# A change to a kernel

A Trainium2 kernel in raw Bass. Each change is traced through the code before it is run; then its result is given, and at the end why.

## The inputs

From the reference program:

~~~python
D_MODEL = 1024
BATCH = 1
SEQ = 512
DEPTH = 1
DEC_BATCH = 1
DEC_SEQ = 512
PAST_LEN = 128
GRID_W = 64
ROPE_THETA = 10000.0
Q_BLOCK = 128
RMS_EPS = 1e-6
GQA_HEADS = 8
GQA_KV_HEADS = 2
GQA_HEAD_DIM = 64
MLA_HEADS = 8
MLA_Q_LORA = 256
MLA_KV_LORA = 128
MLA_NOPE = 64
MLA_ROPE = 32
MLA_V = 64
D_GQA_OUT = GQA_HEADS * GQA_HEAD_DIM
D_MLA_OUT = MLA_HEADS * MLA_V
D_MIX = D_GQA_OUT + D_MLA_OUT
IN_SPLITS = (
    GQA_HEADS * GQA_HEAD_DIM,
    GQA_KV_HEADS * GQA_HEAD_DIM,
    GQA_KV_HEADS * GQA_HEAD_DIM,
    MLA_Q_LORA,
    MLA_KV_LORA,
    MLA_ROPE,
)
D_IN = sum(IN_SPLITS)
N_EXPERTS = 16
CAPACITY_FACTOR = 2
D_FF_EXPERT = 1024
kernel_name = "hybrid_gqa_mla_ec_moe_encoder"
_drawn_inputs = setup_inputs
def setup_inputs(seed: int = 0) -> dict:
    key = jax.random.key(seed)
    ks = jax.random.split(key, 24)
    f32 = jnp.float32
    def nrm(k, shape, fan_in):
        return jax.random.normal(k, shape, f32) * (fan_in ** -0.5)
    def gain(k, n):
        return 1.0 + 0.02 * jax.random.normal(k, (n,), f32)
    return {
        'x_prompt': jax.random.normal(ks[0], (BATCH, SEQ, D_MODEL), f32),
        'x_sample': jax.random.normal(ks[1], (DEC_BATCH, DEC_SEQ, D_MODEL), f32),
        'norm_attn': gain(ks[2], D_MODEL),
        'w_in': nrm(ks[3], (D_MODEL, D_IN), D_MODEL),
        'gqa_q_norm': gain(ks[4], GQA_HEAD_DIM),
        'gqa_k_norm': gain(ks[5], GQA_HEAD_DIM),
        'mla_q_a_norm': gain(ks[6], MLA_Q_LORA),
        'mla_w_uq': nrm(ks[7], (MLA_Q_LORA, MLA_HEADS * (MLA_NOPE + MLA_ROPE)), MLA_Q_LORA),
        'mla_q_nope_norm': gain(ks[8], MLA_NOPE),
        'mla_q_pe_norm': gain(ks[9], MLA_ROPE),
        'mla_kv_a_norm': gain(ks[10], MLA_KV_LORA),
        'mla_w_ukv': nrm(ks[11], (MLA_KV_LORA, MLA_HEADS * (MLA_NOPE + MLA_V)), MLA_KV_LORA),
        'mla_k_nope_norm': gain(ks[12], MLA_NOPE),
        'mla_k_pe_norm': gain(ks[13], MLA_ROPE),
        'out_norm_a': gain(ks[14], D_GQA_OUT),
        'out_norm_b': gain(ks[15], D_MLA_OUT),
        'w_o': nrm(ks[16], (D_MIX, D_MODEL), D_MIX),
        'norm_ffn': gain(ks[17], D_MODEL),
        'w_router': nrm(ks[18], (D_MODEL, N_EXPERTS), D_MODEL),
        'w_gate': nrm(ks[19], (N_EXPERTS, D_MODEL, D_FF_EXPERT), D_MODEL),
        'w_up': nrm(ks[20], (N_EXPERTS, D_MODEL, D_FF_EXPERT), D_MODEL),
        'w_down': nrm(ks[21], (N_EXPERTS, D_FF_EXPERT, D_MODEL), D_FF_EXPERT),
    }
def setup_inputs(seed=0):
    import zlib
    import numpy as np
    out = dict(_drawn_inputs(seed))
    spreads = {}
    factors = {'gqa_q_norm': 4.338,
     'gqa_k_norm': 3.893,
     'mla_q_a_norm': 3.763,
     'mla_q_nope_norm': 4.543,
     'mla_q_pe_norm': 6.606,
     'mla_k_nope_norm': 4.623,
     'mla_k_pe_norm': 7.026,
     'out_norm_a': 4.165,
     'out_norm_b': 4.308,
     'norm_ffn': 4.272}
    for name, (base, spread) in spreads.items():
        noise = np.random.default_rng([zlib.crc32(name.encode()), seed]).standard_normal(out[name].shape)
        drawn = base * np.exp(spread * noise) if base else spread * noise
        out[name] = __import__('jax').numpy.asarray(drawn.astype(out[name].dtype))
    for name, factor in factors.items():
        out[name] = (out[name] * factor).astype(out[name].dtype)
    return out
~~~

## The kernel

This version passes the check below. Parts that the changes do not touch are left out, as marked.

~~~python
from contextlib import ExitStack
import numpy as np
import concourse.bass as bass
from concourse import mybir
F32 = mybir.dt.float32
F32R = mybir.dt.float32r
U32 = mybir.dt.uint32
ALU = mybir.AluOpType
ACT = mybir.ActivationFunctionType
AX = mybir.AxisListType
P = 128
BANK = 512
EPS = 1e-6
SETS, SEQ, D = 2, 512, 1024
GRID_W, ROPE_THETA = 64, 10000.0
TS = SEQ // P
T = SETS * TS
KD = D // P
QH, KVH, HD = 8, 2, 64
MH, Q_LORA, KV_LORA, NOPE, PE_D, VD = 8, 256, 128, 64, 32, 64
QK = NOPE + PE_D
C_K = QH * HD
C_V = C_K + KVH * HD
C_CQ = C_V + KVH * HD
# ... lines 25 to 32 left out
EXPERTS, FF = 16, 1024
CAP = 2 * SEQ // EXPERTS
# ... lines 35 to 68 left out
class Steps:
    def __init__(self, engine, sem):
        self.engine, self.sem, self.n = engine, sem, 0
    def did(self, instruction):
        instruction.then_inc(self.sem, 1)
        self.n += 1
    def wait(self):
        self.engine.wait_ge(self.sem, self.n)
def build(nc, a, out):
# ... lines 78 to 81 left out
    h2_dram = nc.dram_tensor("h2", [T * P, D], F32).ap()
    h2_rows = h2_dram.rearrange("(t p) d -> t p d", p=P)
    with ExitStack() as ctx:
        sb = lambda name, shape, dt=F32: ctx.enter_context(nc.sbuf_tensor(name, shape, dt))
        ps = ctx.enter_context(nc.psum_tensor("ps", [P, 8, BANK], F32))
# ... lines 87 to 89 left out
        k["ident"] = sb("ident", [P, P])
# ... lines 91 to 99 left out
        k["gates"] = sb("gates", [EXPERTS, SETS * CAP])
        k["idx8"] = sb("idx8", [EXPERTS, SETS * CAP], U32)
# ... lines 102 to 176 left out
        wo["h2"] = [om3(f"h2_{i}", [P, D]) for i in range(2)]
        wo["gffn"] = om3("gffn", [P, D])
        wo["sq"] = om3("sqo", [P, D])
        wo["wr"] = om3("wr", [P, KD, EXPERTS])
        wo["small"] = om3("smallo", [P, 128])
        assert om3.at <= weights_at, (om3.at - weights_at)
# ... lines 183 to 185 left out
        assert mm.at <= temps_at
# ... lines 187 to 189 left out
        moe["xe"] = mm("xe", [P, D])
# ... lines 191 to 196 left out
        moe["y"] = mm("y", [P, D])
        moe["gT"] = mm("gT", [P, EXPERTS])
        moe["idxf"] = mm("idxf", [EXPERTS, SETS * CAP])
        moe["idxT"] = mm("idxT", [P, EXPERTS], U32)
        moe["take"] = mm("take", [P, 1], U32)
        moe["give"] = mm("give", [P, 1], U32)
        assert mm.at <= end, (mm.at, end)
# ... lines 204 to 211 left out
def project(nc, s, a, x_dram, k, tp, w, pj, q_rows, kv_rows, w_raw, uq_raw, ukv_raw, ps, banks, o_stored):
    first = s == 0
    x, xhi, xlo, chi, clo, sq, ra, small = (tp[n] for n in ("x", "xhi", "xlo", "chi", "clo", "sq", "ra", "small"))
    ssx, rx = small[:, 0:TS], small[:, TS:2 * TS]
    ssa, rsa = small[:, 8:8 + STATS], small[:, 24:24 + STATS]
    ssk, rsk = small[:, 40:40 + MH], small[:, 48:48 + MH]
    ssb, rsb = small[:, 56:56 + 2 * MH], small[:, 72:72 + 2 * MH]
# ... lines 219 to 222 left out
    with Phase(nc, s) as phase:
# ... lines 224 to 238 left out
        with nc.Block() as block:
            @block.sync
            def _(sp):
                sp.dma_start(x[0][:], x_dram[TS * s]).then_inc(x_loaded[0], 16)
                if first:
                    sp.wait_ge(rows_set, 1)
                    for row, name, n in ((G_ATTN, "norm_attn", D), (G_QA, "mla_q_a_norm", Q_LORA),
                                         (G_KVA, "mla_kv_a_norm", KV_LORA), (G_OUT, "out_norm_a", C_K),
                                         (G_OUT + C_K // P, "out_norm_b", MH * VD)):
# ... lines 248 to 260 left out
            def _(pool):
                steps = Steps(pool, psteps)
                if first:
# ... lines 264 to 266 left out
                    at = 0
                    for name, n in (("gqa_q_norm", HD), ("gqa_k_norm", HD), ("mla_q_pe_norm", PE_D), ("mla_k_pe_norm", PE_D)):
                        pool.dma_start(tp["gb"][:, at:at + n], a[name].partition_broadcast(P)).then_inc(tables_loaded, 16)
                        at += n
                    steps.did(pool.memset(k["minus_half"][:], -0.5))
                    steps.did(pool.memset(k["ident"][:], 0.0))
                    steps.wait()
                    pool.affine_select(out=k["ident"][:], in_=k["ident"][:], compare_op=ALU.not_equal, fill=1.0,
                                       base=0, pattern=[[-1, P]], channel_multiplier=1).then_inc(ident_ready, 1)
                    pool.wait_ge(const_loaded, 16)
                def inverse_root(dst, src, done):
                    steps.did(pool.tensor_scalar(src, src, 1.0, EPS, ALU.mult, ALU.add))
                    steps.wait()
                    pool.tensor_tensor(dst, src, k["minus_half"][:, 0:src.shape[1]], ALU.pow).then_inc(done, 1)
                def mean(src, at):
                    steps.did(pool.tensor_tensor(src, src, k["invn"][:, at:at + src.shape[1]], ALU.mult))
                    steps.wait()
                def x_norm(t):
                    pool.wait_ge(ssx_done, t + 1)
                    steps.did(pool.tensor_scalar(ssx[:, t:t + 1], ssx[:, t:t + 1], 1.0 / D, EPS, ALU.mult, ALU.add))
                    steps.wait()
# ... lines 288 to 290 left out
                for t in range(TS + 2):
                    if t >= 2:
                        pool.wait_ge(stat_k, t - 1)
                        mean(ssk, 0)
                        inverse_root(rsk, ssk, rk_done)
                        pool.wait_ge(stat_b, t - 1)
                        mean(ssb, STATS)
                        inverse_root(rsb, ssb, rb_done)
                    if t < TS:
                        pool.wait_ge(stat_a, t + 1)
                        mean(ssa, 0)
                        inverse_root(rsa, ssa, ra_done)
# ... lines 303 to 305 left out
            def _(pe):
                if first:
                    pe.wait_ge(ident_ready, 1)
                    pe.wait_ge(gains_loaded, 7 * 16)
                    pe.transpose(ps[:, 5, 0:G_ROWS], tp["grow"][:], k["ident"][0:G_ROWS, 0:G_ROWS]).then_inc(gt_ready, 1)
                def x_transposes(t):
# ... lines 312 to 314 left out
                    for b in range(2):
                        for i in range(4):
                            c = 4 * b + i
                            last = pe.transpose(xt_ps[b][:, i * P:(i + 1) * P], x[t % 2][:, c * P:(c + 1) * P], k["ident"][:])
                        last.then_inc(xt_ready, 1)
                x_transposes(0)
                x_transposes(1)
                for t in range(TS + 2):
                    if t >= 2:
# ... lines 324 to 327 left out
                        for n in range(2):
                            cols = slice(n * BANK, (n + 1) * BANK)
                            pe.matmul(u_ps[:, cols], chi[:, 2, :], w["ukvhi"][:, cols], start=True, stop=False)
                            pe.matmul(u_ps[:, cols], chi[:, 2, :], w["ukvlo"][:, cols], start=False, stop=False)
                            last = pe.matmul(u_ps[:, cols], clo[:, 2, :], w["ukvhi"][:, cols], start=False, stop=True)
                        last.then_inc(ukv_done, 1)
                    if t < TS:
                        if t:
                            pe.wait_ge(pj_done, 2 * t)
                        for c in range(KD):
# ... lines 338 to 340 left out
                            for lhs, rhs in ((xhi[t % 2], "whi"), (xhi[t % 2], "wlo"), (xlo[t % 2], "whi")):
                                for lo, up in chunks:
                                    last = pe.matmul(pj_ps[:, lo:up], lhs[:, c, :], w[rhs][:, c, lo:up],
                                                     start=(c == 0 and rhs == "whi" and lhs is xhi[t % 2]),
                                                     stop=(c == KD - 1 and lhs is xlo[t % 2]))
                        last.then_inc(proj_done, 1)
                    if 1 <= t <= TS:
# ... lines 348 to 353 left out
                        for i in range(3):
                            last = pe.transpose(c_ps[:, i * P:(i + 1) * P], pj[:, u, C_CQ + i * P:C_CQ + (i + 1) * P], k["ident"][:])
                        last.then_inc(ct_ready, 1)
                    if t + 2 < TS:
                        x_transposes(t + 2)
                    if 1 <= t <= TS:
# ... lines 360 to 365 left out
                        for n in range(2):
                            dst = u_ps[:, n * BANK:n * BANK + half]
                            for i in range(2):
                                for lhs, rhs in ((chi, "uqhi"), (chi, "uqlo"), (clo, "uqhi")):
                                    last = pe.matmul(dst, lhs[:, i, :], w[rhs][:, i, n * half:(n + 1) * half],
                                                     start=(i == 0 and rhs == "uqhi" and lhs is chi), stop=(i == 1 and lhs is clo))
                        last.then_inc(uq_done, 1)
            @block.scalar
            def _(act):
# ... lines 375 to 385 left out
                def x_high(t):
# ... lines 387 to 398 left out
                    act.activation(sq[:, 0:D], x[t % 2][:], ACT.Square, accum_out=ssx[:, t:t + 1]).then_inc(ssx_done, 1)
# ... lines 400 to 403 left out
                for t in range(TS + 2):
# ... lines 405 to 415 left out
                    if t < TS:
# ... lines 417 to 427 left out
                        act.activation(sq[:], pj_ps, ACT.Square, scale=rx[:, t:t + 1]).then_inc(pj_done, 1)
# ... lines 429 to 436 left out
            def _(dve):
# ... lines 438 to 440 left out
                def rotate(rows_ap, heads, rot, tab_ap, tmp):
# ... lines 442 to 444 left out
                    for b in range(2):
                        for i in range(2):
                            steps.did(dve.tensor_tensor(tv[:, :, i, b, :], v[:, :, i, 1 - b, :],
                                                        sin[:, i, b, :].unsqueeze(1).to_broadcast([P, heads, rot // 4]), ALU.mult))
                    steps.wait()
                    steps.did(dve.tensor_tensor(rows_ap, rows_ap, tab_ap[:, 0, :].unsqueeze(1).to_broadcast([P, heads, rot]), ALU.mult))
                    steps.wait()
                    return dve.tensor_tensor(rows_ap, rows_ap, tmp.rearrange("p (h c) -> p h c", h=heads), ALU.add)
                def split_weights():
                    for i in range(KD):
                        dve.wait_ge(whi_done, i + 1)
                        dve.scalar_tensor_tensor(out=w["wlo"][:, i, :], in0=w_raw[:, i, :], scalar=k["gcol"][:, G_ATTN + i:G_ATTN + i + 1],
                                                 in1=w["whi"][:, i, :].bitcast(F32), op0=ALU.mult, op1=ALU.subtract).then_inc(wlo_done, 1)
                    for i in range(2):
                        dve.wait_ge(whi_done, KD + 1 + i)
                        dve.scalar_tensor_tensor(out=w["uqlo"][:, i, :], in0=uq_raw[:, i, :], scalar=k["gcol"][:, G_QA + i:G_QA + i + 1],
                                                 in1=w["uqhi"][:, i, :].bitcast(F32), op0=ALU.mult, op1=ALU.subtract).then_inc(wlo_done, 1)
                    dve.wait_ge(whi_done, KD + 3)
                    dve.scalar_tensor_tensor(out=w["ukvlo"][:], in0=ukv_raw[:], scalar=k["gcol"][:, G_KVA:G_KVA + 1],
                                             in1=w["ukvhi"][:].bitcast(F32), op0=ALU.mult, op1=ALU.subtract).then_inc(wlo_done, 1)
                def tables():
                    dve.wait_ge(tables_loaded, 5 * 16)
                    at = 0
                    for name, rot, c0 in (("gq", HD, 0), ("gk", HD, 0), ("gqp", PE_D, 2 * HD), ("gkp", PE_D, 2 * HD)):
                        g = tp["gb"][:, at:at + rot]
                        gv = g.rearrange("p (a b q) -> p a b q", a=2, b=2)
                        at += rot
                        cos, sin = k["tab"][:, :, c0:c0 + rot], k["tab"][:, :, c0 + rot:c0 + 2 * rot]
                        steps.did(dve.tensor_tensor(k[name][:, :, 0, :], cos, g.unsqueeze(1).to_broadcast([P, TS, rot]), ALU.mult))
                        sv = sin.rearrange("p i (a b q) -> p i a b q", a=2, b=2)
                        ov = k[name][:, :, 1, :].rearrange("p i (a b q) -> p i a b q", a=2, b=2)
                        for i in range(2):
                            for b in range(2):
                                steps.did(dve.tensor_tensor(ov[:, :, i, b, :], sv[:, :, i, b, :],
                                                            gv[:, i, 1 - b, :].unsqueeze(1).to_broadcast([P, TS, rot // 4]), ALU.mult))
                    steps.wait()
                if first:
# ... lines 482 to 484 left out
                    dve.tensor_scalar(k["gcol"][:, G_QN:G_QN + 1], k["gcol"][:, G_QN:G_QN + 1], float(QK) ** -0.5, None,
                                      ALU.mult).then_inc(gcol_ready, 1)
                def x_low(t):
                    for b in range(2):
                        dve.wait_ge(xhi_done, 2 * t + b + 1)
                        cols = slice(4 * b, 4 * b + 4)
                        dve.tensor_tensor(xlo[t % 2][:, cols, :], xt_ps[b].rearrange("p (a c) -> p a c", a=4),
                                          xhi[t % 2][:, cols, :].bitcast(F32), ALU.subtract).then_inc(xlo_done, 1)
# ... lines 493 to 497 left out
                for t in range(TS + 2):
                    if t >= 2:
# ... lines 500 to 506 left out
                        steps.wait()
                        steps.did(dve.tensor_tensor(tmp, kn, kn, ALU.mult))
                        steps.wait()
                        dve.tensor_reduce(ssk, tmp, AX.X, ALU.add).then_inc(stat_k, 1)
                        steps.did(dve.tensor_copy(kv_rows[:, u, :, NOPE:QK],
# ... lines 512 to 515 left out
                        steps.did(dve.tensor_tensor(tmp, q[:, :, 0:NOPE], q[:, :, 0:NOPE], ALU.mult))
                        steps.wait()
                        steps.did(dve.tensor_reduce(ssb[:, 0:MH], tmp, AX.X, ALU.add))
                        steps.wait()
                        tmp2 = ra[:, 0:MH * PE_D].rearrange("p (h c) -> p h c", h=MH)
                        steps.did(dve.tensor_tensor(tmp2, q[:, :, NOPE:QK], q[:, :, NOPE:QK], ALU.mult))
                        steps.wait()
                        dve.tensor_reduce(ssb[:, MH:2 * MH], tmp2, AX.X, ALU.add).then_inc(stat_b, 1)
                    if 1 <= t <= TS:
                        u = t - 1
                        dve.wait_ge(chi_done, u + 1)
                        dve.tensor_tensor(clo[:], c_ps.rearrange("p (a c) -> p a c", a=3), chi[:].bitcast(F32),
                                          ALU.subtract).then_inc(clo_done, 1)
                    if t < TS:
# ... lines 530 to 532 left out
                        steps.did(dve.tensor_reduce(ssa[:, heads:heads + 1], sq[:, C_CQ:C_CKV], AX.X, ALU.add))
                        steps.did(dve.tensor_reduce(ssa[:, heads + 1:heads + 2], sq[:, C_CKV:C_KPE], AX.X, ALU.add))
                        steps.did(dve.tensor_reduce(ssa[:, heads + 2:heads + 3], sq[:, C_KPE:D_IN], AX.X, ALU.add))
                        dve.tensor_reduce(ssa[:, 0:heads], sq[:, 0:C_V].rearrange("p (h c) -> p h c", h=heads),
                                          AX.X, ALU.add).then_inc(stat_a, 1)
# ... lines 538 to 540 left out
                        steps.did(dve.tensor_scalar(row[:, C_CKV:C_KPE], row[:, C_CKV:C_KPE], rsa[:, heads + 1:heads + 2], None, ALU.mult))
                        dve.tensor_scalar(row[:, C_CQ:C_CKV], row[:, C_CQ:C_CKV], rsa[:, heads:heads + 1], None, ALU.mult).then_inc(c_normed, 1)
                        steps.did(dve.tensor_scalar(row[:, C_KPE:D_IN], row[:, C_KPE:D_IN], rsa[:, heads + 2:heads + 3], None, ALU.mult))
                        qk = row[:, 0:C_V].rearrange("p (h c) -> p h c", h=heads)
                        steps.did(dve.tensor_tensor(qk, qk, broadcast(rsa[:, 0:heads], heads, HD), ALU.mult))
                        steps.wait()
                        kpe = row[:, C_KPE:D_IN].rearrange("p (h c) -> p h c", h=1)
                        steps.did(rotate(kpe, 1, PE_D, k["gkp"][:, t], ra[:, 0:PE_D]))
                        steps.wait()
                        steps.did(rotate(qk[:, 0:QH], QH, HD, k["gq"][:, t], ra[:, 0:C_K]))
                        steps.did(rotate(qk[:, QH:], KVH, HD, k["gk"][:, t], ra[:, C_K:C_V]))
                        steps.wait()
                    if t >= 2:
# ... lines 554 to 557 left out
                        steps.did(dve.tensor_tensor(kn, kn, broadcast(rsk, MH, NOPE), ALU.mult))
                        dve.wait_ge(rb_done, u + 1)
                        steps.did(dve.tensor_tensor(q[:, :, 0:NOPE], q[:, :, 0:NOPE], broadcast(rsb[:, 0:MH], MH, NOPE), ALU.mult))
                        steps.did(dve.tensor_tensor(q[:, :, NOPE:QK], q[:, :, NOPE:QK], broadcast(rsb[:, MH:2 * MH], MH, PE_D), ALU.mult))
                        steps.wait()
                        steps.did(rotate(q[:, :, NOPE:QK], MH, PE_D, k["gqp"][:, u], ra[:, 0:MH * PE_D]))
                        steps.wait()
def attend(nc, s, a, k, att, wo, pj, q_rows, kv_rows, ps, banks, o_rows, o_stored, wo_loaded):
# ... lines 566 to 581 left out
    S_BANKS, T_BANKS, OT_BANK, O_BANK, PREP = (0, 1, 2), (3, 4), 5, 6, 7
    PAIRS = NU // 2
    pthi, ptlo, ot, otv = (att[n] for n in ("pthi", "ptlo", "ot", "otv"))
    with Phase(nc, s) as phase:
# ... lines 586 to 592 left out
        with nc.Block() as block:
# ... lines 594 to 598 left out
            def pair_cols(u):
                return slice(u % 2 * P, (u % 2 + 1) * P)
            @block.sync
            def _(sp):
# ... lines 603 to 607 left out
                sp.dma_start(o_rows[TS * s:TS * (s + 1)].rearrange("t p d -> p t d"), pj[:, :, 0:D]).then_inc(o_stored, 16)
            @block.tensor
            def _(pe):
                def prepare(kind, h):
# ... lines 612 to 614 left out
                    for i in range(TS):
                        if h < QH:
                            c = h * HD if kind == "q" else C_K + h // GROUP * HD
# ... lines 618 to 621 left out
                        last = pe.transpose(dst, src, k["ident"][:])
                    last.then_inc(prep_ready, 1)
                def scores(u):
# ... lines 625 to 629 left out
                    dst, q, kk, cols = ps[:, S_BANKS[u % 3], :], h % 2, key_of[h] % 2, slice(i * P, (i + 1) * P)
                    if h < QH:
                        pe.matmul(dst, qhi[q][:, cols], khi[kk][:], start=True, stop=False)
                        last = pe.matmul(dst, qhi[q][:, cols], klo[kk][:], start=False, stop=True)
                    else:
                        pe.matmul(dst, qhi[q][0:QK, cols], khi[kk][0:QK, :], start=True, stop=False)
                        pe.matmul(dst, qhi[q][0:QK, cols], klo[kk][0:QK, :], start=False, stop=False)
                        last = pe.matmul(dst, qlo[q][0:QK, cols], khi[kk][0:QK, :], start=False, stop=True)
                    last.then_inc(score_ready, 1)
                def transpose_probs(u):
# ... lines 640 to 642 left out
                    for i in range(TS):
                        cols = slice(i * P, (i + 1) * P)
                        last = pe.transpose(ps[:, T_BANKS[u % 2], cols], att["p"][u % 2][:, cols], k["ident"][:])
                    last.then_inc(pt_ready, 1)
                def values(m):
# ... lines 648 to 654 left out
                    cols = slice(qi * P, (qi + 2) * P)
                    for part, i in [("hi", 0)] + [("lo", i) for i in range(TS)] + [("hi", i) for i in range(1, TS)]:
                        if part == "hi":
                            last = pe.matmul(ps[:, OT_BANK, cols], v[:, i].rearrange("p a c -> p (a c)"), pthi[m % 2][:, i, :],
# ... lines 659 to 661 left out
                    last.then_inc(pv_done, 1)
                def transpose_output(h):
# ... lines 664 to 666 left out
                    for i in range(TS):
                        last = pe.transpose(ps[:, O_BANK, i * VD:(i + 1) * VD], ot[:, i * P:(i + 1) * P], k["ident"][0:VD, 0:VD])
                    last.then_inc(o_ready, 1)
# ... lines 670 to 683 left out
            def _(act):
# ... lines 685 to 710 left out
                for u in range(NU + STEPS):
# ... lines 712 to 724 left out
                    if u < NU:
# ... lines 726 to 728 left out
                        act.activation(att["p"][u % 2][:], ps[:, S_BANKS[u % 3], :], ACT.Exp, bias=att["nmax"][:, u:u + 1],
                                       accum_out=att["sum"][:, u:u + 1]).then_inc(exp_done, 1)
# ... lines 731 to 740 left out
            def _(dve):
                def prepare(kind, h):
# ... lines 743 to 745 left out
                    if h < QH and kind == "q":
                        dst = qhi[h % 2]
                        dve.scalar_tensor_tensor(out=dst[HD:P, :], in0=src[0:HD, :], scalar=float(HD) ** -0.5,
                                                 in1=dst[0:HD, :].bitcast(F32), op0=ALU.mult, op1=ALU.subtract).then_inc(prep_lo, 1)
                    elif h < QH:
                        kk = key_of[h] % 2
                        for rows in (slice(0, HD), slice(HD, P)):
                            last = dve.tensor_tensor(klo[kk][rows, :], src[0:HD, :], khi[kk][rows, :].bitcast(F32), ALU.subtract)
                        last.then_inc(prep_lo, 1)
                    else:
                        hi, lo = (qhi[h % 2], qlo[h % 2]) if kind == "q" else (khi[key_of[h] % 2], klo[key_of[h] % 2])
                        g = G_QN if kind == "q" else G_KN
                        dve.scalar_tensor_tensor(out=lo[0:QK, :], in0=src[0:QK, :], scalar=k["gcol"][0:QK, g:g + 1],
                                                 in1=hi[0:QK, :].bitcast(F32), op0=ALU.mult, op1=ALU.subtract).then_inc(prep_lo, 1)
                for kind, h in due.get(-1, []):
                    prepare(kind, h)
                for u in range(NU + STEPS):
                    if u < NU:
                        dve.wait_ge(score_ready, u + 1)
                        dve.tensor_reduce(att["nmax"][:, u:u + 1], ps[:, S_BANKS[u % 3], :], AX.X, ALU.max,
                                          negate=True).then_inc(max_done, 1)
# ... lines 767 to 772 left out
                    if 0 <= u - 3 < NU:
# ... lines 774 to 776 left out
                        dve.tensor_tensor(ptlo[v // 2 % 2][:, :, cols], ps[:, T_BANKS[v % 2], :].rearrange("p (a c) -> p a c", a=TS),
                                          pthi[v // 2 % 2][:, :, cols].bitcast(F32), ALU.subtract).then_inc(ptlo_done, 1)
                    if u % TS == 0 and u < NU and key_of[u // TS] != (key_of[u // TS - 1] if u else -1):
# ... lines 780 to 782 left out
                        dve.tensor_tensor(v[:, :, 1, :], value_of(h), v[:, :, 0, :].bitcast(F32), ALU.subtract).then_inc(vlo_done, 1)
                    for kind, h in due.get(u, []):
                        prepare(kind, h)
                    if last_set and u % 8 == 5 and u // 8 < KD:
                        i = u // 8
                        dve.wait_ge(wo_hi, i + 1)
                        dve.scalar_tensor_tensor(out=wo["lo"][:, i, :], in0=wo["raw"][:, i, :], scalar=k["gcol"][:, G_OUT + i:G_OUT + i + 1],
                                                 in1=wo["hi"][:, i, :].bitcast(F32), op0=ALU.mult, op1=ALU.subtract).then_inc(wo_lo, 1)
                    if u >= 9 and (u - 9) % TS == 0:
                        h = (u - 9) // TS
                        cols = slice(TS * h, TS * (h + 1))
                        dve.wait_ge(exp_done, TS * (h + 1))
                        dve.reciprocal(att["rsum"][:, cols], att["sum"][:, cols]).then_inc(rsum_done, 1)
                        dve.wait_ge(o_ready, h + 1)
                        dve.wait_ge(rsum_done, h + 1)
                        dve.tensor_tensor(pj[:, :, h * VD:(h + 1) * VD],
                                          ps[:, O_BANK, 0:TS * VD].rearrange("p (i c) -> p i c", i=TS),
                                          att["rsum"][:, cols].unsqueeze(2).to_broadcast([P, TS, VD]), ALU.mult).then_inc(o_done, 1)
def load_chunk(sp, a, moe, raw_loaded, e, j):
    slot = moe["raw"][j % RING]
    if j < 8:
        half, group, name = j // 4, j % 4 // 2, "w_gate" if j % 2 == 0 else "w_up"
        src = a[name][bass.ds(e, 1), group * CK * P:(group + 1) * CK * P, half * BANK:(half + 1) * BANK]
        src = src.rearrange("e (k p) n -> p (e k) n", p=P)
        dst = slot[:].rearrange("p (k n) -> p k n", k=CK)
    else:
        i = 2 * (j - 8)
        src = a["w_down"][bass.ds(e, 1), i * P:(i + 2) * P, :].rearrange("e (k p) n -> p (e k) n", p=P)
        dst = slot[:].rearrange("p (k n) -> p k n", k=2)
    sp.dma_start(dst, src).then_inc(raw_loaded[j % RING], 16)
# ... lines 813 to 822 stand in the diff
        o_loaded, xr_loaded = [sem("o_loaded0"), sem("o_loaded1")], [sem("xr_loaded0"), sem("xr_loaded1")]
        small_loaded, x1_stored, h2_stored = sem("small_loaded"), [sem("x1_stored0"), sem("x1_stored1")], [sem("h2_stored0"), sem("h2_stored1")]
        sso_done, ro_done, on_done = sem("sso_done"), sem("ro_done"), sem("on_done")
        ot_ready, othi_done, otlo_done = sem("ot_ready"), sem("othi_done"), sem("otlo_done")
        wo_done, x1_done, ss2_done, r2_done, h2_done = sem("wo_done"), sem("x1_done"), sem("ss2_done"), sem("r2_done"), sem("h2_done")
        ht_ready, ht_copied, lg_ready = sem("ht_ready"), sem("ht_copied"), sem("lg_ready")
        lmax_done, lexp_done, lrec_done, aff_done = sem("lmax_done"), sem("lexp_done"), sem("lrec_done"), sem("aff_done")
        at_ready, at_done, psteps, vsteps = sem("at_ready"), sem("at_done"), sem("pool_steps_r"), sem("vector_steps_r")
        with nc.Block() as block:
            @block.sync
            def _(sp):
                sp.wait_ge(o_stored, 16 * SETS)
                sp.dma_start(gffn[:], a["norm_ffn"].partition_broadcast(P)).then_inc(small_loaded, 16)
                sp.dma_start(wr[:], a["w_router"].rearrange("(k p) e -> p k e", p=P)).then_inc(small_loaded, 16)
                for t in range(T):
                    if t >= 2:
                        sp.wait_ge(ot_ready, 2 * (t - 1))
                        sp.wait_ge(x1_done, 2 * (t - 1))
                    sp.dma_start(o[t % 2][:], o_rows[t]).then_inc(o_loaded[t % 2], 16)
                    sp.dma_start(xr[t % 2][:], x_dram[t]).then_inc(xr_loaded[t % 2], 16)
                    if t < RING:
                        load_chunk(sp, a, moe, raw_loaded, 0, t)
            @block.gpsimd
            def _(pool):
                steps = Steps(pool, psteps)
                def inverse_root(dst, src, n, done):
# ... lines 849 to 863 stand in the diff
                for i in range(2):
                    pool.wait_ge(x1_stored[i], 16 * T // 2)
                    pool.wait_ge(h2_stored[i], 16 * T // 2)
# ... lines 867 to 881 stand in the diff
                        if u:
                            pe.wait_ge(x1_done, 2 * u)
                        for c in range(KD):
                            for lhs, rhs in ((othi[u % 2], "hi"), (othi[u % 2], "lo"), (otlo[u % 2], "hi")):
                                for n in range(2):
                                    cols = slice(n * BANK, (n + 1) * BANK)
                                    last = pe.matmul(WO[:, cols], lhs[:, c, :], wo[rhs][:, c, cols],
# ... lines 889 to 894 stand in the diff
                        if u:
                            pe.wait_ge(at_done, u)
                        pe.transpose(AT, aff, k["ident"][:]).then_inc(at_ready, 1)
                    if 2 <= t <= T + 1:
                        u = t - 2
                        pe.wait_ge(h2_done, u + 1)
                        if u:
                            pe.wait_ge(ht_copied, 2 * u)
                        for b in range(2):
                            for i in range(4):
                                c = 4 * b + i
                                last = pe.transpose(ps[:, HT[b], i * P:(i + 1) * P], h2[u % 2][:, c * P:(c + 1) * P], k["ident"][:])
                            last.then_inc(ht_ready, 1)
                        if u == 0:
                            pe.wait_ge(small_loaded, 32)
                        else:
                            pe.wait_ge(lexp_done, u)
                        for c in range(KD):
                            pe.wait_ge(ht_copied, 2 * u + c // 4 + 1)
                            last = pe.matmul(LG, h2T[:, c, :], wr[:, c, :], start=(c == 0), stop=(c == KD - 1))
# ... lines 915 to 929 stand in the diff
                                act.wait_ge(wo_done, t - 1)
                            act.activation(othi[t % 2][:, 4 * b:4 * b + 4, :], ps[:, OT[b], :].rearrange("p (a c) -> p a c", a=4),
                                           ACT.Copy).then_inc(othi_done, 1)
# ... lines 933 to 942 stand in the diff
                            act.wait_ge(ht_ready, 2 * u + b + 1)
                            if u and b == 0:
                                act.wait_ge(lg_ready, u)
                            act.activation(h2T[:, 4 * b:4 * b + 4, :], ps[:, HT[b], :].rearrange("p (a c) -> p a c", a=4),
                                           ACT.Copy).then_inc(ht_copied, 1)
# ... lines 948 to 1008 stand in the diff
    X, G, U, Y = (0, 1), (2, 3), (4, 5), (6, 7)
    LAST = EXPERTS - 1
    with Phase(nc, "m") as phase:
        sem = phase.sem
        hi_done, lo_done, chunk_used = sem("hi_done"), sem("lo_done"), sem("chunk_used")
        idx_float, route_ready, gates_ready, idx_ready = sem("idx_float"), sem("route_ready"), sem("gates_ready"), sem("idx_ready")
        xe_loaded, xt_ready, xehi_done, xelo_done = sem("xe_loaded"), sem("xe_transposed"), sem("xehi_done"), sem("xelo_done")
        gu_done, silu_done, h_done = sem("gu_done"), sem("silu_done"), sem("h_done")
        ht_ready, hthi_done, htlo_done = sem("h_transposed"), sem("hthi_done"), sem("htlo_done")
        y_ready, y_done, y_free, added = sem("y_ready"), sem("y_done"), sem("y_free"), sem("added")
        vsteps, psteps = sem("vector_steps_e"), sem("pool_steps_e")
        with nc.Block() as block:
# ... lines 1021 to 1061 left out
            def _(pe):
                def transposes(src, bank, cols, ready):
                    for i in range(4):
                        last = pe.transpose(ps[:, bank, i * P:(i + 1) * P], src[:, cols + i * P:cols + (i + 1) * P], k["ident"][:])
                    last.then_inc(ready, 1)
                def gate_up(e, j):
# ... lines 1068 to 1071 left out
                    for i in range(CK):
                        c = group * CK + i
                        cols = slice(i * BANK, (i + 1) * BANK)
# ... lines 1075 to 1078 left out
                        for bank, w in ((G[half], g), (U[half], u)):
                            last = pe.matmul(ps[:, bank, :], xelo[:, c, :], hi[w][:, cols], start=False, stop=stop)
                            if i == CK - 1 and not (stop and bank == U[half]):
                                last.then_inc(chunk_used, 1)
                    if c == KD - 1:
                        last.then_inc(gu_done, 1)
                def down(e, j):
                    pe.wait_ge(lo_done, e * CHUNKS + j + 1)
                    w = j % RING
                    for i in range(2):
                        f = 2 * (j - 8) + i
                        for lhs, part in ((hthi, hi), (hthi, lo), (htlo, hi)):
                            for n in range(2):
                                cols = slice(i * D + n * BANK, i * D + (n + 1) * BANK)
                                last = pe.matmul(ps[:, Y[n], :], lhs[:, f, :], part[w][:, cols],
                                                 start=(f == 0 and part is hi and lhs is hthi), stop=(f == KD - 1 and lhs is htlo))
                    last.then_inc(y_ready if j == CHUNKS - 1 else chunk_used, 1)
                def expert(e, more):
# ... lines 1097 to 1100 left out
                    transposes(h, X[0], 0, ht_ready)
# ... lines 1102 to 1105 left out
                    transposes(h, X[1], BANK, ht_ready)
                    down(e, 9)
                    if more:
                        pe.wait_ge(xe_loaded, 16 * e + 32)
                        transposes(xe, X[0], 0, xt_ready)
                    pe.wait_ge(htlo_done, 2 * e + 2)
                    down(e, 10)
                    if more:
                        transposes(xe, X[1], BANK, xt_ready)
                    down(e, 11)
                pe.wait_ge(route_ready, 1)
                pe.transpose(ps[:, Y[0], 0:EXPERTS], k["gates"][:], k["ident"][0:EXPERTS, 0:EXPERTS])
                pe.transpose(ps[:, Y[0], P:P + EXPERTS], moe["idxf"][:], k["ident"][0:EXPERTS, 0:EXPERTS]).then_inc(route_ready, 1)
                pe.wait_ge(xe_loaded, 16)
                transposes(xe, X[0], 0, xt_ready)
                transposes(xe, X[1], BANK, xt_ready)
# ... lines 1122 to 1139 left out
            def _(act):
                def split(e, j, wait=True):
                    act.wait_ge(raw_loaded[j % RING], 16 * (e * (CHUNKS // RING) + j // RING + 1))
                    if wait:
                        wait_used(act, e, j)
                    act.activation(hi[j % RING][:], raw[j % RING][:], ACT.Copy).then_inc(hi_done, 1)
                def high(dst, b, ready, n, done):
                    act.wait_ge(ready, n)
                    act.activation(dst[:, 4 * b:4 * b + 4, :], ps[:, X[b], :].rearrange("p (a c) -> p a c", a=4), ACT.Copy).then_inc(done, 1)
# ... lines 1149 to 1177 left out
                for j in range(RING):
                    split(0, j, wait=False)
# ... lines 1180 to 1186 left out
            def _(dve):
                steps = Steps(dve, vsteps)
                def split(e, j):
                    dve.wait_ge(hi_done, e * CHUNKS + j + 1)
                    dve.tensor_tensor(lo[j % RING][:], raw[j % RING][:], hi[j % RING][:].bitcast(F32), ALU.subtract).then_inc(lo_done, 1)
                def low(dst, part, b, ready, n, done):
                    dve.wait_ge(ready, n)
                    cols = slice(4 * b, 4 * b + 4)
                    dve.tensor_tensor(dst[:, cols, :], ps[:, X[b], :].rearrange("p (a c) -> p a c", a=4),
                                      part[:, cols, :].bitcast(F32), ALU.subtract).then_inc(done, 1)
                def product(e, half):
                    cols = slice(half * BANK, (half + 1) * BANK)
                    dve.wait_ge(silu_done, 2 * e + half + 1)
                    dve.tensor_tensor(h[:, cols], ps[:, U[half], :], silu[:, cols], ALU.mult).then_inc(h_done, 1)
                def expert(e, more):
# ... lines 1202 to 1207 left out
                    split(e, 10)
                    split(e, 11)
                    product(e, 1)
                    if more:
                        split(e + 1, 0)
                        split(e + 1, 1)
                    low(htlo, hthi, 1, hthi_done, 2 * e + 2, htlo_done)
                    if more:
                        split(e + 1, 2)
                        low(xelo, xehi, 0, xehi_done, 2 * e + 3, xelo_done)
                        split(e + 1, 3)
# ... lines 1219 to 1225 stand in the diff
                dve.wait_ge(route_ready, 2)
                dve.tensor_copy(moe["idxT"][:], ps[:, Y[0], P:P + EXPERTS]).then_inc(idx_ready, 1)
                dve.tensor_copy(moe["gT"][:], ps[:, Y[0], 0:EXPERTS]).then_inc(gates_ready, 1)
                for j in range(RING):
                    split(0, j)
                for b in range(2):
                    low(xelo, xehi, b, xehi_done, b + 1, xelo_done)
                with dve.Fori(0, LAST) as e:
                    expert(e, True)
                expert(LAST, False)
# ... lines 1236 to 1238 left out
def kernel(x_prompt, x_sample, **weights):
# ... lines 1240 to 1244 left out
    named = {"x": _np.concatenate([_np.asarray(x_prompt).reshape(SEQ, D), _np.asarray(x_sample).reshape(SEQ, D)]),
# ... lines 1246 to 1249 left out
    out = nc.dram_tensor("out", (SETS * SEQ, D), _mybir.dt.float32, kind="ExternalOutput").ap()
# ... lines 1251 to 1253 left out
    return got[0:SEQ].reshape(1, SEQ, D), got[SEQ:].reshape(1, SEQ, D)
~~~

## The check

Each version is built for the chip and then run in the instruction-level simulator with its race detector on. The run must end, and the outputs must be finite and agree with the reference within bounds. A version can fail by a data race, a semaphore race, a deadlock, NaN or inf, wrong values, a read of memory that it has not written, or a refusal by the build. The simulator fills memory that was never written with NaN and refuses most reads of bytes that still belong to an earlier tile. The race detector takes semaphore waits and drains, with what follows from them, as order. Queue order serves between TensorE's matmuls and transposes, except in the row-tile case below; on another engine it does not order a compute instruction's write after an earlier compute instruction's read, whatever the distance. It also counts as data races, when nothing orders them, two engines on one PSUM bank and 32-partition quadrant, reads included; two matmuls from different row tiles of one tiling mode into one bank and quadrant; and two Pool instructions in which different Q7 cores both read or both write the same 16 partitions, the cores being counted from each operand's start partition. A wait on an engine's compute instruction covers its earlier compute instructions. Most reads of SBUF or PSUM bytes last written under another tensor's name are refused, padding included.

## Change 1, to the kernel above

~~~diff
--- before.py
+++ after.py
@@ -813,10 +813,11 @@
 def route(nc, a, x_dram, k, wo, moe, ps, banks, o_rows, out_rows, h2_rows, raw_loaded, o_stored):
     o, xr, h2, gffn, sq, wr, small = (wo[n] for n in ("o", "x", "h2", "gffn", "sq", "wr", "small"))
     othi, otlo, x1, h2T = (wo[n] for n in ("othi", "otlo", "x1", "h2T"))
-    sso, ro = small[:, 0:2], small[:, 2:4]
-    ss2, r2 = small[:, 4:5], small[:, 5:6]
-    lmax, lsum, lrec = small[:, 6:7], small[:, 7:8], small[:, 8:9]
-    aff = small[:, 16:16 + EXPERTS]
+    column = lambda at, t, n=1: small[:, at + n * t:at + n * t + n]
+    sso, ro = (lambda t: column(0, t, 2)), (lambda t: column(16, t, 2))
+    ss2, r2 = (lambda t: column(32, t)), (lambda t: column(40, t))
+    lmax, lsum, lrec = (lambda t: column(48, t)), (lambda t: column(56, t)), (lambda t: column(64, t))
+    aff = small[:, 72:72 + EXPERTS]
     OT, WO, HT, LG, AT = (0, 1), banks(2, 2), (4, 5), ps[:, 6, 0:EXPERTS], ps[0:EXPERTS, 7, 0:P]
     with Phase(nc, "m") as phase:
         sem = phase.sem
@@ -849,15 +850,17 @@
                     steps.did(pool.tensor_scalar(src, src, 1.0 / n, EPS, ALU.mult, ALU.add))
                     steps.wait()
                     pool.tensor_tensor(dst, src, k["minus_half"][:, 0:src.shape[1]], ALU.pow).then_inc(done, 1)
+                def group_norm(t):
+                    pool.wait_ge(sso_done, 2 * t + 2)
+                    inverse_root(ro(t), sso(t), C_K, ro_done)
+                group_norm(0)
                 for t in range(T + 1):
-                    if t < T:
-                        pool.wait_ge(sso_done, 2 * t + 2)
-                        inverse_root(ro, sso, C_K, ro_done)
+                    if t + 1 < T:
+                        group_norm(t + 1)
                     if t >= 1:
                         u = t - 1
                         pool.wait_ge(ss2_done, u + 1)
-                        inverse_root(r2, ss2, D, r2_done)
-                        pool.wait_ge(x1_done, 2 * u + 2)
+                        inverse_root(r2(u), ss2(u), D, r2_done)
                         pool.dma_start(out_rows[u], x1[u % 2][:]).then_inc(x1_stored[u % 2], 16)
                         pool.wait_ge(h2_done, u + 1)
                         pool.dma_start(h2_rows[u], h2[u % 2][:]).then_inc(h2_stored[u % 2], 16)
@@ -867,15 +870,6 @@
             @block.tensor
             def _(pe):
                 for t in range(T + 3):
-                    if t < T:
-                        pe.wait_ge(on_done, 2 * t + 2)
-                        if t:
-                            pe.wait_ge(otlo_done, 2 * t)
-                        for b in range(2):
-                            for i in range(4):
-                                c = 4 * b + i
-                                last = pe.transpose(ps[:, OT[b], i * P:(i + 1) * P], o[t % 2][:, c * P:(c + 1) * P], k["ident"][:])
-                            last.then_inc(ot_ready, 1)
                     if 1 <= t <= T:
                         u = t - 1
                         pe.wait_ge(otlo_done, 2 * u + 2)
@@ -889,6 +883,15 @@
                                                      start=(c == 0 and rhs == "hi" and lhs is othi[u % 2]),
                                                      stop=(c == KD - 1 and lhs is otlo[u % 2]))
                         last.then_inc(wo_done, 1)
+                    if t < T:
+                        pe.wait_ge(on_done, 2 * t + 2)
+                        if t:
+                            pe.wait_ge(otlo_done, 2 * t)
+                        for b in range(2):
+                            for i in range(4):
+                                c = 4 * b + i
+                                last = pe.transpose(ps[:, OT[b], i * P:(i + 1) * P], o[t % 2][:, c * P:(c + 1) * P], k["ident"][:])
+                            last.then_inc(ot_ready, 1)
                     if t >= 3:
                         u = t - 3
                         pe.wait_ge(aff_done, u + 1)
@@ -915,15 +918,20 @@
                         last.then_inc(lg_ready, 1)
             @block.scalar
             def _(act):
+                def squares(t):
+                    act.wait_ge(o_loaded[t % 2], 16 * (t // 2 + 1))
+                    if t:
+                        act.wait_ge(sso_done, 2 * t)
+                        if t >= 3:
+                            act.wait_ge(ss2_done, t - 2)
+                    for n in range(2):
+                        cols = slice(n * C_K, (n + 1) * C_K)
+                        act.activation(sq[:, cols], o[t % 2][:, cols], ACT.Square, accum_out=sso(t)[:, n:n + 1]).then_inc(sso_done, 1)
+                squares(0)
                 for t in range(T + 2):
+                    if t + 1 < T:
+                        squares(t + 1)
                     if t < T:
-                        act.wait_ge(o_loaded[t % 2], 16 * (t // 2 + 1))
-                        if t:
-                            act.wait_ge(ro_done, t)
-                            act.wait_ge(ss2_done, t - 1) if t > 1 else None
-                        for n in range(2):
-                            cols = slice(n * C_K, (n + 1) * C_K)
-                            act.activation(sq[:, cols], o[t % 2][:, cols], ACT.Square, accum_out=sso[:, n:n + 1]).then_inc(sso_done, 1)
                         for b in range(2):
                             act.wait_ge(ot_ready, 2 * t + b + 1)
                             if t >= 2 and b == 0:
@@ -933,10 +941,8 @@
                     if 1 <= t <= T:
                         u = t - 1
                         act.wait_ge(x1_done, 2 * u + 2)
-                        act.wait_ge(sso_done, 2 * min(t + 1, T))
-                        if u:
-                            act.wait_ge(r2_done, u)
-                        act.activation(sq[:], x1[u % 2][:], ACT.Square, accum_out=ss2).then_inc(ss2_done, 1)
+                        act.wait_ge(sso_done, 2 * min(t + 2, T))
+                        act.activation(sq[:], x1[u % 2][:], ACT.Square, accum_out=ss2(u)).then_inc(ss2_done, 1)
                     if t >= 2:
                         u = t - 2
                         for b in range(2):
@@ -948,61 +954,69 @@
                         act.wait_ge(lmax_done, u + 1)
                         if u:
                             act.wait_ge(at_ready, u)
-                        act.activation(aff, LG, ACT.Exp, bias=lmax, accum_out=lsum).then_inc(lexp_done, 1)
+                        act.activation(aff, LG, ACT.Exp, bias=lmax(u), accum_out=lsum(u)).then_inc(lexp_done, 1)
             @block.vector
             def _(dve):
                 steps = Steps(dve, vsteps)
+                def group_rows(t):
+                    dve.wait_ge(ro_done, t + 1)
+                    for n in range(2):
+                        cols = slice(n * C_K, (n + 1) * C_K)
+                        dve.tensor_scalar(o[t % 2][:, cols], o[t % 2][:, cols], ro(t)[:, n:n + 1], None, ALU.mult).then_inc(on_done, 1)
+                group_rows(0)
                 for t in range(T + 3):
-                    if t < T:
-                        dve.wait_ge(ro_done, t + 1)
-                        for n in range(2):
-                            cols = slice(n * C_K, (n + 1) * C_K)
-                            dve.tensor_scalar(o[t % 2][:, cols], o[t % 2][:, cols], ro[:, n:n + 1], None, ALU.mult).then_inc(on_done, 1)
-                        for b in range(2):
-                            dve.wait_ge(othi_done, 2 * t + b + 1)
-                            dve.tensor_tensor(otlo[t % 2][:, 4 * b:4 * b + 4, :], ps[:, OT[b], :].rearrange("p (a c) -> p a c", a=4),
-                                              othi[t % 2][:, 4 * b:4 * b + 4, :].bitcast(F32), ALU.subtract).then_inc(otlo_done, 1)
                     if 1 <= t <= T:
                         u = t - 1
                         dve.wait_ge(wo_done, u + 1)
                         dve.wait_ge(xr_loaded[u % 2], 16 * (u // 2 + 1))
                         if u >= 2:
                             dve.wait_ge(x1_stored[u % 2], 16 * (u // 2))
-                            dve.wait_ge(h2_stored[u % 2], 16 * (u // 2))
+                            dve.wait_ge(h2_done, u - 1)
                         for n in range(2):
                             cols = slice(n * BANK, (n + 1) * BANK)
                             dve.tensor_tensor(x1[u % 2][:, cols], WO[:, cols], xr[u % 2][:, cols], ALU.add).then_inc(x1_done, 1)
+                    if t < T:
+                        for b in range(2):
+                            dve.wait_ge(othi_done, 2 * t + b + 1)
+                            dve.tensor_tensor(otlo[t % 2][:, 4 * b:4 * b + 4, :], ps[:, OT[b], :].rearrange("p (a c) -> p a c", a=4),
+                                              othi[t % 2][:, 4 * b:4 * b + 4, :].bitcast(F32), ALU.subtract).then_inc(otlo_done, 1)
+                    if t + 1 < T:
+                        group_rows(t + 1)
+                    if 1 <= t <= T:
                         if u == 0:
                             dve.wait_ge(small_loaded, 32)
+                        if u >= 2:
+                            dve.wait_ge(h2_stored[u % 2], 16 * (u // 2))
                         dve.wait_ge(x1_done, 2 * u + 2)
                         dve.wait_ge(r2_done, u + 1)
-                        dve.scalar_tensor_tensor(out=h2[u % 2][:], in0=x1[u % 2][:], scalar=r2, in1=gffn[:],
+                        dve.scalar_tensor_tensor(out=h2[u % 2][:], in0=x1[u % 2][:], scalar=r2(u), in1=gffn[:],
                                                  op0=ALU.mult, op1=ALU.mult).then_inc(h2_done, 1)
                     if t >= 3:
                         u = t - 3
                         dve.wait_ge(at_ready, u + 1)
                         dve.tensor_copy(k["affT"][:, u * P:(u + 1) * P], AT).then_inc(at_done, 1)
-                        if u == TS - 1:
-                            dve.wait_ge(at_done, u + 1)
-                            top_tokens(dve, k, 0, steps)
                     if 2 <= t <= T + 1:
                         u = t - 2
                         dve.wait_ge(lg_ready, u + 1)
-                        dve.tensor_reduce(lmax, LG, AX.X, ALU.max, negate=True).then_inc(lmax_done, 1)
+                        dve.tensor_reduce(lmax(u), LG, AX.X, ALU.max, negate=True).then_inc(lmax_done, 1)
                         dve.wait_ge(lexp_done, u + 1)
-                        dve.reciprocal(lrec, lsum).then_inc(lrec_done, 1)
+                        dve.reciprocal(lrec(u), lsum(u)).then_inc(lrec_done, 1)
                         dve.wait_ge(lrec_done, u + 1)
-                        dve.tensor_scalar(aff, aff, lrec, None, ALU.mult).then_inc(aff_done, 1)
-def top_tokens(dve, k, s, steps):
+                        dve.tensor_scalar(aff, aff, lrec(u), None, ALU.mult).then_inc(aff_done, 1)
+                    if t >= 3 and TS - 1 <= t - 3 < TS - 1 + CAP // 8:
+                        dve.wait_ge(at_done, t - 2)
+                        top_eight(dve, k, 0, t - 3 - (TS - 1), steps)
+                for r in range(max(0, T - TS + 1), CAP // 8):
+                    top_eight(dve, k, 0, r, steps)
+def top_eight(dve, k, s, r, steps):
     aff = k["affT"][:, s * SEQ:(s + 1) * SEQ]
-    for r in range(CAP // 8):
-        cols = slice(s * CAP + 8 * r, s * CAP + 8 * r + 8)
-        steps.did(dve.max(k["gates"][:, cols], aff))
-        steps.wait()
-        steps.did(dve.max_index(k["idx8"][:, cols], k["gates"][:, cols], aff))
-        steps.wait()
-        steps.did(dve.match_replace(aff, k["gates"][:, cols], aff, -1.0))
-        steps.wait()
+    cols = slice(s * CAP + 8 * r, s * CAP + 8 * r + 8)
+    steps.did(dve.max(k["gates"][:, cols], aff))
+    steps.wait()
+    steps.did(dve.max_index(k["idx8"][:, cols], k["gates"][:, cols], aff))
+    steps.wait()
+    steps.did(dve.match_replace(aff, k["gates"][:, cols], aff, -1.0))
+    steps.wait()
 def experts(nc, a, k, moe, ps, banks, out, h2_dram, raw_loaded):
     raw, hi, lo = moe["raw"], moe["hi"], moe["lo"]
     xe, xehi, xelo, silu, h, hthi, htlo, y = (moe[n] for n in ("xe", "xehi", "xelo", "silu", "h", "hthi", "htlo", "y"))
@@ -1219,7 +1233,8 @@
                         low(xelo, xehi, 1, xehi_done, 2 * e + 4, xelo_done)
                         split(e + 1, 4)
                         split(e + 1, 5)
-                top_tokens(dve, k, 1, steps)
+                for r in range(CAP // 8):
+                    top_eight(dve, k, 1, r, steps)
                 steps.did(dve.tensor_copy(moe["idxf"][:], k["idx8"][:]))
                 steps.wait()
                 dve.tensor_scalar(moe["idxf"][:, CAP:2 * CAP], moe["idxf"][:, CAP:2 * CAP], float(SEQ), None, ALU.add).then_inc(route_ready, 1)
~~~

### Trace

1. Hunks in order, with T = 8, TS = 4, CAP = 64, KD = 8.
 - Names: `sso`, `ro`, `ss2`, `r2`, `lmax`, `lsum`, `lrec` become functions of t over `small`; `aff` moves to columns 72:88.
 - Pool: `group_norm(0)` comes first, `group_norm(t + 1)` inside the loop; the wait on `x1_done` before the `out_rows` DMA goes.
 - PE: the O transposes (banks 0,1) move behind the output matmul (banks 2,3).
 - ACT: `squares(t + 1)` runs one tile ahead; waits on `ro_done` and `r2_done` go; the ss2 wait becomes `2 * min(t + 2, T)`.
 - DVE: x1 comes first, then otlo, `group_rows(t + 1)`, h2; the `h2_stored` wait moves to h2 and `h2_done, u - 1` is new before x1.
 - Selection: `top_tokens` is split into `top_eight` rounds, spread over t in route, and looped in experts.

2. Columns of `small` ([P, 128]). `column(0, t, 2)` gives 0:2 to 14:16; ro gives 16:18 to 30:32; ss2 32 to 39; r2 40 to 47; lmax 48 to 55; lsum 56 to 63; lrec 64 to 71; aff 72:88. No two overlap and 88 is below 128. First writers: sso and ss2 by ACT `accum_out`, ro and r2 by Pool `pow`, lmax by the DVE reduce, lsum by Exp, lrec by `reciprocal`. Each reader waits on the matching semaphore. Each tile owns its columns, so the removed `ro_done` and `r2_done` waits no longer protect a reused statistic.

3. Start-up, by hand. SP loads o[0], o[1] with no wait. ACT `squares(0)` gives sso_done 2; Pool `group_norm(0)` gives ro_done 1; DVE `group_rows(0)` gives on_done 2; PE t=0 transposes give ot_ready 2. ACT t=0 does `squares(1)` (sso_done 4), then othi(0). DVE t=0 does otlo(0) (otlo_done 2), then `group_rows(1)` on ro_done 2, supplied by Pool t=0. Nothing here is circular.

4. Can the early squares deadlock? ACT t=1 does `squares(2)` on o_loaded[0] >= 32. SP t=2 issues that load after ot_ready 2 and x1_done 2. x1(0) is the first thing in DVE t=1 and needs wo_done 1; PE t=1 runs that matmul first, needing otlo_done 2 from DVE t=0. None of this needs ACT t=1. Had PE or DVE kept the old order, x1(0) would sit behind othi(1); the reordering removes that. Then PE transposes(1) has on_done 4 from DVE t=0, ACT does othi(1), ss2(0) with sso_done 6, Pool `group_norm(3-1)` and r2(0), and DVE otlo(1), `group_rows(2)`, h2(0).

5. Middle trip, t=3. ACT `squares(4)` needs SP t=4: ot_ready 6 (PE t=2) and x1_done 6. x1(2) is first in DVE t=3 and needs wo_done 3, x1_stored[0] 16 (Pool t=1) and h2_done 1 (DVE t=1). PE t=3 reaches wo(2) after LG(0), which needed ht_copied 2 from ACT t=2. DVE t=2 ended on lexp_done 1, also from ACT t=2. PE then does transposes(3), AT(0) on aff_done 1, and HT(1) on h2_done 2, all supplied by DVE t=2. LG(1) gets ht_copied 4 from ACT t=3. ACT Exp(1) waits at_ready 1, which precedes LG(1) on PE. The trip closes.

6. Last trips. At t=7 neither `squares(8)` nor `group_norm(8)` nor `group_rows(8)` is issued; ss2(6) waits `2 * min(9, 8)` = 16, reached. At t=8 PE does wo(7), DVE x1(7) and h2(7), ACT ss2(7), Pool r2(7) and the two stores. At t=9 softmax(7) follows HT(7); at t=10 AT(7) and its copy give at_done 8. All counts are met.

7. Is `sq` safe between ACT writes? `squares(t)` waits sso_done 2t, and from t=3 ss2_done t-2; the last ss2 issued before it is ss2(t-3), count t-2. ss2(u) waits for `squares(t + 1)` by count. The gap is t=7, where no squares stands between ss2(5) and ss2(6). ss2(6) waits x1_done 14; DVE issued x1(6) after h2(5), which waited r2_done 6, and Pool produced that after ss2_done 6. The order follows. For ss2(7), x1_done 16 follows h2(6) and r2_done 7 in the same way.

8. Buffer x1. Writing x1(2) over x1[0]: the store is covered by x1_stored[0] 16, the DVE read in h2(0) by `h2_done, u - 1` = 1, and the ACT read in ss2(0) by the r2_done that h2(0) waited on. For u=7: x1_stored[1] 48 and h2_done 6. Pool's DMA lost its `x1_done` wait, but ss2_done u+1 comes from an ACT instruction that waited x1_done 2u+2, so the data is complete.

9. Buffer h2. h2(2) over h2[0] waits h2_stored[0] 16. PE's HT(0) reads are ordered by lg_ready 1, waited in DVE t=2 softmax, and h2(2) is in DVE t=3. The old write is covered by the h2_done wait before x1. Only one store per parity is in flight, so the Trainium skill's DMA page warning (DMA: Bandwidth & Descriptors) about two DMAs sharing one semaphore is not met.

10. Buffer o. `group_rows(t + 1)` scales o[(t+1)%2] in place after ro_done t+2, hence after both squares. The overwriting load waits ot_ready 2(t-1), which follows on_done and the squares. PE transposes(t+1) wait on_done. xr is released by x1_done.

11. othi, otlo and PSUM. othi(3) waits wo_done 2, the matmul that last read slot 1; otlo(3) follows othi_done. Banks 0,1: transposes(t) wait otlo_done 2t, and otlo follows othi per bank. The Trainium skill's PSUM page (Partial Sum Buffer) makes any two engines on one bank and quadrant an error, reads included: ACT and DVE take each OT bank in turn through `othi_done`. Banks 2,3: wo(u) waits x1_done 2u. Banks 4 to 7 keep ht_copied, lexp_done and at_done; LG is read by DVE, then by ACT after lmax_done. The moved transposes are on other banks than x1's reads.

12. Does single-buffered `aff` survive? Exp(u) waits at_ready u, so PE has read aff(u-1); that transpose had waited aff_done u. DVE then scales after lexp_done and lrec_done.

13. Selection rounds. `3 <= t - 3 < 11` with t up to 10 gives t = 6..10, r = 0..4. The tail `range(max(0, 5), 8)` gives 5, 6, 7. All eight run once, in order. At t=6 copies u=0..3 exist and `at_done, t - 2` = 4 covers them; later copies go to columns 512 and up, away from set 0. Each round ends in `steps.wait()`, so the next `dve.max` sees the replaced values. At t=10 the wait is at_done 8, covering set 1 too.

14. Variable `u` in the second `1 <= t <= T` block of DVE: still t-1 from the first block, since `group_rows` has its own scope. Experts calls `top_eight(dve, k, 1, r, steps)` for r = 0..7 with its own `steps`: the same instruction sequence as before, ahead of the `idxf` copy.

15. Weighing: no cycle, unordered pair or changed value was found. The riskiest new access is ss2(6) rewriting `sq` after ss2(5) with no `squares` between; `act.wait_ge(x1_done, 2 * u + 2)` closes it through h2(5)'s `r2_done` wait. The version is forecast to pass.

Verdict before the run: it passes the check (chance of passing: 92 in 100).

### Result

The version passed the check.

## Why change 1 passed

A near version deadlocked:

~~~text
DeadlockException: Deadlock detected!
simulate(): machine quiescent with 19 timeline(s) still parked — deadlock:
  core 0 I-6652: parked on SemWait { wait: SyncWait { sync_type: semaphore, id: 124, ant_name: Some("x1_done_m"), wait_mode: sem_ge_imm, wait_value: Some(4), wait_reg: None }, receive_overhead_ns: 0 }
  core 0 I-6684: parked on SemWait { wait: SyncWait { sync_type: semaphore, id: 117, ant_name: Some("sso_done_m"), wait_mode: sem_ge_imm, wait_value: Some(6), wait_reg: None }, receive_overhead_ns: 35 }
[cut]
~~~

From that version to this one:

~~~diff
--- before.py
+++ after.py
@@ -923,6 +923,6 @@
                     if t:
                         act.wait_ge(sso_done, 2 * t)
-                        if t >= 2:
-                            act.wait_ge(ss2_done, t - 1)
+                        if t >= 3:
+                            act.wait_ge(ss2_done, t - 2)
                     for n in range(2):
                         cols = slice(n * C_K, (n + 1) * C_K)
~~~

The riskiest place is the look-ahead on ScalarE. `squares(t + 1)` now runs at the top of trip t, before that trip's `ss2`. In trip t-1, `squares(t)` therefore follows only `ss2(0)` to `ss2(t-3)`, so t-2 increments of `ss2_done` are already issued ahead of it. The passing code waits for exactly that: `if t >= 3:` with `act.wait_ge(ss2_done, t - 2)`.

The near version waited for `t - 1` from t = 2. In trip 1, `squares(2)` needed `ss2_done` 1, whose only source, `ss2(0)`, stood later on the same in-order queue. ScalarE blocked itself.

The message fits. I-6684, on `sso_done_m` >= 6, is likely Pool's `group_norm(2)`, since `squares(2)` never ran. I-6652, on `x1_done_m` >= 4, is likely the sync queue in trip 3: x1(1) sits behind DVE's otlo(1), which needs othi(1) from the blocked ScalarE. ScalarE's own wait is not in the printed part.

The looser count still protects `sq`: it covers the last `ss2` issued before each `squares`. The reverse direction is kept by `act.wait_ge(sso_done, 2 * min(t + 2, T))`. The deciding rule comes from the code's program order, plus the skill's statement that ScalarE's queue is strict FIFO.

On a chip. No chip run of this version is shown, and a pass in the simulator leaves that open.

The trace in hindsight. The forecast was right. Step 7 decided it: "the last ss2 issued before it is ss2(t-3), count t-2" is the count that separates this version from the near one. Recounted, `squares(3)` waits 1 after `ss2(0)`, and `squares(7)` waits 5 after `ss2(4)`. Steps 4 and 5 walked trips 1 and 3 for deadlock and followed `o_loaded`; `squares(2)` in trip 1 has no `ss2_done` wait in the passing code, but step 5 left out the wait for 2 in `squares(4)`. Step 7 used that wait for the safety of `sq` and did not name the self-blocking risk. Two remarks do not match the code. Step 4 says that x1(0) would sit behind othi(1) if PE or DVE had kept the old order; that holds for DVE, whose otlo(1) would come first, but not for PE alone, because transposes(1) needs only on_done 4 and otlo_done 2, both from DVE t=0. Step 3 says that SP loads o[0] and o[1] with no wait; SP first waits for `o_stored`, and only the waits inside the loop are absent for these two. The pass settles, for the simulator, the gap at t = 7 and the removed `x1_done` wait before the `out_rows` store. Apart from reading `banks(2, 2)` as banks 2,3, no step rested on left-out lines.

To carry over. When a stage is hoisted one trip ahead on an in-order engine queue, recount each of its waits on that same engine's semaphore against the increments issued before its new place; one too many blocks the engine on itself.
